# A change to a kernel

A Trainium2 kernel in Tile for eight cores. Each change is traced through the code before it is run; then its result is given, and at the end why.

## The inputs

From the reference program:

~~~python
D_MODEL = 2048
BATCH = 1
SEQ = 256
DEPTH = 1
CHUNK = 64
Q_BLOCK = 128
D_CONV = D_MODEL // 2
D_ATTN = D_MODEL - D_CONV
N_HEADS = 8
HEAD_DIM = D_ATTN // N_HEADS // 2
V_DIM = 2 * HEAD_DIM
CONV_WIDTH = 31
N_GROUPS = 4
EXPERTS_PER_GROUP = 8
N_EXPERTS = N_GROUPS * EXPERTS_PER_GROUP
TOP_K = 2
D_EXPERT = 512
D_Q = N_HEADS * 2 * HEAD_DIM
D_V = N_HEADS * V_DIM
D_IN = 2 * D_CONV + 2 * D_Q + D_V
EPS = 1e-6
kernel_name = "hymba_conformer_diffattn_hiermoe_block"
_drawn_inputs = setup_float32
def setup_float32(seed: int = 0) -> dict:
    key = jax.random.key(0)
    ks = jax.random.split(key, 24)
    nrm = lambda k, shape, s: jax.random.normal(k, shape, jnp.float32) * s
    L = DEPTH
    return {
        "x": nrm(ks[0], (BATCH, SEQ, D_MODEL), 1.0),
        "norm1_g": 1.0 + nrm(ks[1], (L, D_MODEL), 0.02),
        "w_in": nrm(ks[2], (L, D_MODEL, D_IN), D_MODEL ** -0.5),
        "conv_dw_kernel": nrm(ks[3], (L, CONV_WIDTH, D_CONV), CONV_WIDTH ** -0.5),
        "conv_dw_bias": nrm(ks[4], (L, D_CONV), 0.02),
        "conv_ln_g": 1.0 + nrm(ks[5], (L, D_CONV), 0.02),
        "conv_ln_b": nrm(ks[6], (L, D_CONV), 0.02),
        "q_norm_g": 1.0 + nrm(ks[7], (L, 2, HEAD_DIM), 0.02),
        "k_norm_g": 1.0 + nrm(ks[8], (L, 2, HEAD_DIM), 0.02),
        "lambda_q1": nrm(ks[9], (L, HEAD_DIM), 0.1),
        "lambda_k1": nrm(ks[10], (L, HEAD_DIM), 0.1),
        "lambda_q2": nrm(ks[11], (L, HEAD_DIM), 0.1),
        "lambda_k2": nrm(ks[12], (L, HEAD_DIM), 0.1),
        "subln_g": 1.0 + nrm(ks[13], (L, V_DIM), 0.02),
        "w_out": nrm(ks[14], (L, D_CONV + D_V, D_MODEL), (D_CONV + D_V) ** -0.5),
        "norm2_g": 1.0 + nrm(ks[15], (L, D_MODEL), 0.02),
        "w_group": nrm(ks[16], (L, D_MODEL, N_GROUPS), D_MODEL ** -0.5),
        "b_group": nrm(ks[17], (L, N_GROUPS), 0.01),
        "w_router": nrm(ks[18], (L, N_GROUPS, D_MODEL, EXPERTS_PER_GROUP), D_MODEL ** -0.5),
        "b_router": nrm(ks[19], (L, N_GROUPS, EXPERTS_PER_GROUP), 0.01),
        "w_gate": nrm(ks[20], (L, N_EXPERTS, D_MODEL, D_EXPERT), D_MODEL ** -0.5),
        "w_up": nrm(ks[21], (L, N_EXPERTS, D_MODEL, D_EXPERT), D_MODEL ** -0.5),
        "w_down": nrm(ks[22], (L, N_EXPERTS, D_EXPERT, D_MODEL), D_EXPERT ** -0.5),
    }
def setup_float32(seed=0):
    import zlib
    import numpy as np
    out = dict(_drawn_inputs(seed))
    spreads = {}
    factors = {'conv_ln_g': 7.878,
     'lambda_q1': 2.862,
     'lambda_k1': 4.396,
     'b_group': 26.112,
     'b_router': 15.378,
     'conv_ln_b': 6.842,
     'q_norm_g': 5.19,
     'k_norm_g': 4.46,
     'lambda_k2': 3.823,
     'subln_g': 7.346,
     'norm2_g': 3.041}
    for name, (base, spread) in spreads.items():
        noise = np.random.default_rng([zlib.crc32(name.encode()), seed]).standard_normal(out[name].shape)
        drawn = base * np.exp(spread * noise) if base else spread * noise
        out[name] = __import__('jax').numpy.asarray(drawn.astype(out[name].dtype))
    for name, factor in factors.items():
        out[name] = (out[name] * factor).astype(out[name].dtype)
    return out
def setup_inputs():
    return {k: jnp.asarray(v).astype(jnp.bfloat16) for k, v in setup_float32(0).items()}
~~~

## The kernel

This version passes the check below.

~~~python
import concourse.bass as bass
from concourse import mybir
from concourse.libnrt import PhysicalAddress
from concourse.replica_groups import get_dma_mask_from_physical, logical_to_physical_core_id
ALL = ("core_a", "core_b", "hbm")
BF = mybir.dt.bfloat16
F16 = mybir.dt.float16
F32 = mybir.dt.float32
OP = mybir.AluOpType
AF = mybir.ActivationFunctionType
AX = mybir.AxisListType
EPS = 1e-6
LAM0 = 0.2
BIG = 1e30
GROUPS = [list(range(8))]
C = 64
NL = 50
NR = 20
DEPTH = 4
def input_shard_spec():
    return {
        "conv_dw_kernel": (None, None, ALL),
        "conv_dw_bias": (None, ALL),
        "conv_ln_g": (None, ALL),
        "conv_ln_b": (None, ALL),
        "w_out": (None, None, ALL),
        "norm2_g": (None, ALL),
        "w_group": (None, ALL, None),
        "w_router": (None, None, ALL, None),
        "w_gate": (None, ALL, None, None),
        "w_up": (None, ALL, None, None),
        "w_down": (None, None, None, ALL),
    }
def kernel(tc, ins, outs):
    nc = tc.nc
    V, S, G, T = nc.vector, nc.scalar, nc.gpsimd, nc.tensor
    out = outs[0]
    def allgather(every, mine, pattern="R p f -> S p R f"):
        with tc.collective(replica_groups=GROUPS, shared_outs=[every], sems=1) as cc:
            (recv,) = cc.sems
            inc = cc.remote_dma_broadcast_einops(every, mine, remote_sem=recv, repeat=pattern)
            cc.wait_inc(recv, inc, acquire=[every])
    with (
        tc.sbuf_pool(name="wts", bufs=1) as wpool,
        tc.sbuf_pool(name="keep", bufs=1) as keep,
        tc.psum_pool(name="psA", bufs=2) as ps_tp,
        tc.psum_pool(name="psB", bufs=4) as ps_mm,
        tc.psum_pool(name="psC", bufs=1) as ps_acc,
    ):
        def bank(name, dt=F32, n=512):
            return ps_mm.tile([128, n], dt, name=name, tag="mm")
        def tbank(name, dt=F32, n=512):
            return ps_tp.tile([128, n], dt, name=name, tag="tp")
        identf = keep.tile([128, 128], F32, name="identf")
        identh = keep.tile([128, 128], F16, name="identh")
        identb = keep.tile([128, 128], BF, name="identb")
        onesf = keep.tile([128, 128], F32, name="onesf")
        mhalf = keep.tile([128, 8], F32, name="mhalf")
        tri = keep.tile([128, 128], F16, name="tri")
        onesh = keep.tile([128, 128], F16, name="onesh")
        iota_s = keep.tile([128, C], F16, name="iota_s")
        iota_p = keep.tile([128, 1], F32, name="iota_p")
        xs = keep.tile([128, 2, 256], BF, name="xs")
        h = keep.tile([128, 2, 256], F32, name="h")
        g2 = keep.tile([128, 256], BF, name="g2")
        rb = keep.tile([128, 36], F32, name="rb")
        all2a = keep.tile([128, 8, 74], F32, name="all2a")
        m2r = keep.tile([128, 2, 37], F32, name="m2r")
        mine2 = keep.tile([128, 2, 256], BF, name="mine2")
        def warm_pe(n):
            pw = tbank("pw", n=256)
            for _ in range(n):
                T.matmul(pw[:, 0:128], identb[:], identb[:], start=True, stop=True)
        ep_pool = tc.sbuf_pool(name="ep", bufs=1)
        ET = mybir.EngineType
        with ep_pool as ep, tc.manual_schedule(engines={ET.PE, ET.DVE, ET.Activation, ET.Pool}):
            wo = ep.tile([128, 16, 256], BF, name="wo")
            qk = ep.tile([128, 2, 256], F32, name="qk")
            qsq = ep.tile([128, 2, 4, 64], F32, name="qsq")
            qT = ep.tile([128, 2, 256], F32, name="qT")
            kT = ep.tile([128, 256], F32, name="kT")
            qss = ep.tile([128, 2, 4], F32, name="qss")
            qrs = ep.tile([128, 2, 4], F32, name="qrs")
            vt = ep.tile([128, 2, 128], F16, name="vt")
            hpad = ep.tile([128, 286], F16, name="hpad")
            thb = ep.tile([128, 256], F32, name="thb")
            yc = ep.tile([128, 2, 256], F32, name="yc")
            z = ep.tile([128, 256], F32, name="z")
            thz = ep.tile([128, 256], F32, name="thz")
            allc = ep.tile([128, 8, 256], F16, name="allc")
            nm = ep.tile([128, 2, 2], F32, name="nm")
            se = ep.tile([128, 2, 2], F32, name="se")
            pr = [ep.tile([128, 2, 128], F32, name="pr0"), ep.tile([128, 2, 256], F32, name="pr1")]
            am = [ep.tile([128, 128], F16, name="am0"), ep.tile([128, 256], F16, name="am1")]
            with tc.sbuf_pool(name="early1", bufs=1, side="right") as e1:
                x = e1.tile([128, 2, 2048], BF, name="x")
                win = e1.tile([128, 16, 5, 128], BF, name="win")
                xh = [e1.tile([128, 256], F16, name=f"xh{i}") for i in range(16)]
                xl = [e1.tile([128, 256], F16, name=f"xl{i}") for i in range(16)]
                for hf in range(2):
                    for t in range(2):
                        hs = slice(hf * 1024, hf * 1024 + 1024)
                        nc.sync.dma_start(out=x[:, t, hs], in_=ins["x"][0, t * 128 : (t + 1) * 128, hs])
                prm = ep.tile([53, 128], BF, name="prm")
                G.dma_start(out=prm[0:16, :], in_=ins["norm1_g"][0].rearrange("(k c) -> k c", c=128))
                nc.scalar.dma_start(out=prm[16:47, :], in_=ins["conv_dw_kernel"][0])
                G.dma_start(out=prm[47:48, :], in_=ins["conv_dw_bias"][:, :])
                nc.scalar.dma_start(out=prm[48:49, :], in_=ins["conv_ln_g"][:, :])
                G.dma_start(out=prm[49:50, :], in_=ins["conv_ln_b"][:, :])
                nc.scalar.dma_start(out=prm[50:51, :], in_=ins["subln_g"][:, :])
                G.memset(onesf[:], 1.0)
                G.affine_select(out=identf[:], in_=onesf[:], pattern=[[-1, 128]], compare_op=OP.is_equal, fill=0.0, base=0, channel_multiplier=1)
                G.dma_start(out=prm[51:53, :], in_=ins["norm2_g"][0].rearrange("(k c) -> k c", c=128))
                G.memset(mhalf[:], -0.5)
                gqkb = ep.tile([128, 256], BF, name="gqkb")
                pid_s = nc.sync.partition_id()
                wsrc = ins["w_in"][0].rearrange("(k p) c -> p k c", p=128)
                for j in (1, 0, 2, 3, 4):
                    if j == 2:
                        nc.sync.dma_start(out=gqkb[:, 0:128], in_=ins["q_norm_g"][0].flatten().partition_broadcast(128))
                        nc.sync.dma_start(out=gqkb[:, 128:256], in_=ins["k_norm_g"][0].flatten().partition_broadcast(128))
                    nc.sync.dma_start(out=win[:, :, j, :], in_=wsrc[:, :, bass.ds(pid_s * 128 + j * 1024, 128)])
                wosrc = ins["w_out"][0].rearrange("(k p) c -> p k c", p=128)
                for i in range(2):
                    nc.sync.dma_start(out=wo[:, i * 8 : i * 8 + 8, :], in_=wosrc[:, i * 8 : i * 8 + 8, :])
                nc.sync.dma_start(
                    out=xs[:], in_=ins["x"][0].rearrange("(t p) c -> p t c", p=128)[:, :, bass.ds(pid_s * 256, 256)]
                )
                pid_v = nc.vector.partition_id()
                V.tensor_copy(out=onesh[:], in_=onesf[:])
                V.tensor_copy(out=identb[:], in_=identf[:])
                V.tensor_copy(out=identh[:], in_=identf[:])
                warm = ep.tile([128, 1], F32, name="warm")
                S.activation(out=warm[:], in_=onesf[:, 0:1], func=AF.Exp)
                ss1 = ep.tile([128, 2, 2], F32, name="ss1")
                rs1 = ep.tile([128, 2], F32, name="rs1")
                jA = h[:].rearrange("p a b -> p (a b)").bitcast(BF)
                jV = qk[:].rearrange("p a b -> p (a b)").bitcast(BF)
                for hf in range(2):
                    hs = slice(hf * 1024, hf * 1024 + 1024)
                    S.activation(out=jA, in_=x[:, 0, hs], func=AF.Square, accum_out=ss1[:, 0, hf : hf + 1])
                    V.scalar_tensor_tensor(out=jV, in0=x[:, 1, hs], scalar=1.0, in1=x[:, 1, hs], op0=OP.mult, op1=OP.mult, accum_out=ss1[:, 1, hf : hf + 1])
                V.tensor_tensor(out=rs1[:], in0=ss1[:, :, 0], in1=ss1[:, :, 1], op=OP.add)
                V.tensor_scalar(out=rs1[:], in0=rs1[:], scalar1=1.0 / 2048, scalar2=EPS, op0=OP.mult, op1=OP.add)
                G.tensor_tensor(out=rs1[:], in0=rs1[:], in1=mhalf[:, 0:2], op=OP.pow)
                lamb = ep.tile([128, 4, 64], BF, name="lamb")
                for i, n in enumerate(("lambda_q1", "lambda_k1", "lambda_q2", "lambda_k2")):
                    nc.scalar.dma_start(out=lamb[:, i, :], in_=ins[n][0].partition_broadcast(128))
                warm_pe(24)
                pps = tbank("pps", BF, 54)
                T.transpose(pps[:, 0:53], prm[:], identb[0:53, 0:53])
                pt = ep.tile([128, 53], F32, name="pt")
                V.tensor_copy(out=pt[:], in_=pps[:, 0:53])
                cdiag = ep.tile([128, 31, 128], BF, name="cdiag")
                for j in range(10, 14):
                    V.tensor_scalar(out=cdiag[:, j, :], in0=identb[:], scalar1=pt[:, 16 + j : 17 + j], scalar2=None, op0=OP.mult)
                dhi = ep.tile([128, 2, 128], BF, name="dhi")
                dlo = ep.tile([128, 2, 128], BF, name="dlo")
                for t in range(2):
                    V.tensor_scalar(out=dhi[:, t, :], in0=identf[:], scalar1=rs1[:, t : t + 1], scalar2=None, op0=OP.mult)
                    V.scalar_tensor_tensor(out=dlo[:, t, :], in0=identf[:], scalar=rs1[:, t : t + 1], in1=dhi[:, t, :], op0=OP.mult, op1=OP.subtract)
                for j in range(14, 20):
                    V.tensor_scalar(out=cdiag[:, j, :], in0=identb[:], scalar1=pt[:, 16 + j : 17 + j], scalar2=None, op0=OP.mult)
                wrb = ep.tile([128, 2, 36], BF, name="wrb")
                wrg = ep.tile([128, 2, 36], F32, name="wrg")
                rbb = ep.tile([128, 36], BF, name="rbb")
                mq = ep.tile([128, 128], BF, name="mq")
                mk = ep.tile([128, 256], BF, name="mk")
                G.dma_start(out=g2[:], in_=ins["norm2_g"][0].partition_broadcast(128))
                G.dma_start(out=wrb[:, :, 0:4], in_=ins["w_group"][0].rearrange("(k p) c -> p k c", p=128))
                G.memset(mq[:], 0.0)
                G.memset(mq[0:1, 0:64], 1.0)
                G.memset(mk[:], 0.0)
                G.memset(mk[0:1, 192:256], -BIG)
                G.memset(hpad[:, 0:30], 0.0)
                G.memset(qT[:], 0.0)
                for k in range(2):
                    G.dma_start(
                        out=wrb[:, k, 4:36].rearrange("p (g c) -> p g c", g=4),
                        in_=ins["w_router"][0, :, k * 128 : (k + 1) * 128, :].rearrange("g p c -> p g c"),
                    )
                G.dma_start(out=rbb[:, 0:4], in_=ins["b_group"][0].partition_broadcast(128))
                G.dma_start(out=rbb[:, 4:36], in_=ins["b_router"][0].flatten().partition_broadcast(128))
                for j in range(10):
                    G.tensor_scalar(out=cdiag[:, j, :], in0=identb[:], scalar1=pt[:, 16 + j : 17 + j], scalar2=None, op0=OP.mult)
                pb_ = bank("pb_", n=256)
                pa_ = bank("pa_", n=256)
                def conv_proj(k):
                    for m, o in ((1, pb_), (0, pa_)):
                        T.matmul(o[:], win[:, k, m, :], xh[k][:], start=k == 0, stop=k == 15)
                for k2 in range(8):
                    xp = tbank("xp") if k2 % 4 < 2 else ps_acc.tile([128, 512], F32, name="xp", tag=f"acc{k2 % 2}")
                    for kk in range(2):
                        k = 2 * k2 + kk
                        for t in range(2):
                            o = xp[:, kk * 256 + t * 128 : kk * 256 + (t + 1) * 128]
                            T.matmul(o, x[:, t, k * 128 : (k + 1) * 128], dhi[:, t, :], start=True, stop=False)
                            T.matmul(o, x[:, t, k * 128 : (k + 1) * 128], dlo[:, t, :], start=False, stop=True)
                    for kk in range(2):
                        k = 2 * k2 + kk
                        S.mul(out=xh[k][:], in_=xp[:, kk * 256 : (kk + 1) * 256], mul=pt[:, k : k + 1])
                    for kk in range(2):
                        k = 2 * k2 + kk
                        V.scalar_tensor_tensor(out=xl[k][:], in0=xp[:, kk * 256 : (kk + 1) * 256], scalar=pt[:, k : k + 1], in1=xh[k][:], op0=OP.mult, op1=OP.subtract)
                    if k2 >= 2:
                        conv_proj(2 * k2 - 4)
                        conv_proj(2 * k2 - 3)
                for k in range(12, 16):
                    conv_proj(k)
                S.activation(out=thb[:], in_=pb_[:], func=AF.Tanh, scale=0.5)
                for j in range(20, 31):
                    V.tensor_scalar(out=cdiag[:, j, :], in0=identb[:], scalar1=pt[:, 16 + j : 17 + j], scalar2=None, op0=OP.mult)
                V.scalar_tensor_tensor(out=hpad[:, 30:286], in0=thb[:], scalar=1.0, in1=pa_[:], op0=OP.add, op1=OP.mult)
                pq = [bank("pq0", n=256), bank("pq1", n=256)]
                def proj(j, t, ks, lo):
                    src = xl if lo else xh
                    for k in ks:
                        T.matmul(
                            pq[j][:, t * 128 : (t + 1) * 128], src[k][:, t * 128 : (t + 1) * 128], win[:, k, 2 + j, :],
                            start=k == 0 and not lo, stop=k == 15 and lo,
                        )
                G.affine_select(out=tri[:], in_=onesh[:], pattern=[[1, 128]], compare_op=OP.is_gt, fill=0.0, base=0, channel_multiplier=-1)
                G.iota(iota_s[:], pattern=[[1, C]], base=0, channel_multiplier=0, allow_small_or_imprecise_dtypes=True)
                G.iota(iota_p[0:64, :], pattern=[[0, 1]], base=0, channel_multiplier=1, allow_small_or_imprecise_dtypes=True)
                G.iota(iota_p[64:128, :], pattern=[[0, 1]], base=0, channel_multiplier=1, allow_small_or_imprecise_dtypes=True)
                proj(0, 0, range(16), False)
                pc = bank("pc", n=256)
                for j in range(31):
                    T.matmul(pc[:], cdiag[:, j, :], hpad[:, j : j + 256], start=j == 0, stop=j == 30)
                S.activation(out=yc[:, 0, :], in_=pc[:], func=AF.Identity, scale=0.5, bias=pt[:, 47:48])
                S.activation(out=yc[:, 1, :], in_=yc[:, 0, :], func=AF.Square)
                proj(0, 0, range(16), True)
                proj(0, 1, range(16), False)
                pst = tbank("pst", n=4)
                for s in range(2):
                    for t in range(2):
                        T.matmul(pst[:, 2 * s + t : 2 * s + t + 1], yc[:, s, t * 128 : (t + 1) * 128], onesf[:, 0:1], start=True, stop=True)
                st_m = ep.tile([128, 4], F32, name="st_m")
                st_a = ep.tile([128, 8, 4], F32, name="st_a")
                S.mul(out=st_m[:], in_=pst[:], mul=1.0 / 1024)
                allgather(st_a[:], st_m[:])
                proj(0, 1, range(16), True)
                lnh = ep.tile([128, 2], F32, name="lnh")
                V.tensor_scalar(out=lnh[:], in0=pt[:, 48:50], scalar1=0.5, scalar2=None, op0=OP.mult)
                sg8 = ep.tile([128, 1], F32, name="sg8")
                V.tensor_scalar(out=sg8[:], in0=pt[:, 50:51], scalar1=1.0 - LAM0, scalar2=None, op0=OP.mult)
                gqk = ep.tile([128, 256], F32, name="gqk")
                V.tensor_scalar(out=gqk[:, 0:128], in0=gqkb[:, 0:128], scalar1=0.125, scalar2=None, op0=OP.mult)
                V.tensor_copy(out=gqk[:, 128:256], in_=gqkb[:, 128:256])
                def qk_square(j):
                    S.activation(out=qsq[:, j].rearrange("p a b -> p (a b)"), in_=pq[j][:], func=AF.Square)
                    V.tensor_reduce(out=qss[:, j, :], in_=qsq[:, j], axis=AX.X, op=OP.add)
                    V.tensor_scalar(out=qss[:, j, :], in0=qss[:, j, :], scalar1=1.0 / 64, scalar2=EPS, op0=OP.mult, op1=OP.add)
                    G.tensor_tensor(out=qrs[:, j, :], in0=qss[:, j, :], in1=mhalf[:, 0:4], op=OP.pow)
                    V.tensor_tensor(
                        out=qk[:, j, :].rearrange("p (t c) -> p t c", t=2),
                        in0=pq[j][:].rearrange("p (t c) -> p t c", t=2),
                        in1=gqk[:, j * 128 : (j + 1) * 128].unsqueeze(1).to_broadcast([128, 2, 128]),
                        op=OP.mult,
                    )
                def qk_scale(j):
                    V.tensor_tensor(
                        out=qk[:, j, :].rearrange("p (a b) -> p a b", b=64),
                        in0=qk[:, j, :].rearrange("p (a b) -> p a b", b=64),
                        in1=qrs[:, j, :].unsqueeze(2).to_broadcast([128, 4, 64]),
                        op=OP.mult,
                    )
                qk_square(0)
                proj(1, 0, range(16), False)
                proj(1, 0, range(16), True)
                proj(1, 1, range(16), False)
                qk_scale(0)
                pqk = tbank("pqk")
                def qk_transpose(j):
                    for t in range(2):
                        T.transpose(pqk[:, j * 256 + t * 128 : j * 256 + (t + 1) * 128], qk[:, j, t * 128 : (t + 1) * 128], identf[:])
                mine_c = ep.tile([128, 256], F16, name="mine_c")
                mine_a = ep.tile([128, 256], F16, name="mine_a")
                st = ep.tile([128, 4], F32, name="st")
                m2 = ep.tile([128, 2], F32, name="m2")
                var = ep.tile([128, 2], F32, name="var")
                lrs = ep.tile([128, 4], F32, name="lrs")
                V.tensor_reduce(out=st[:], in_=st_a[:].rearrange("p r c -> p c r"), axis=AX.X, op=OP.add)
                V.tensor_tensor(out=m2[:], in0=st[:, 0:2], in1=st[:, 0:2], op=OP.mult)
                V.scalar_tensor_tensor(out=var[:], in0=st[:, 2:4], scalar=EPS, in1=m2[:], op0=OP.add, op1=OP.subtract)
                G.tensor_tensor(out=lrs[:, 0:2], in0=var[:], in1=mhalf[:, 0:2], op=OP.pow)
                V.scalar_tensor_tensor(out=lrs[:, 2:4], in0=st[:, 0:2], scalar=-1.0, in1=lrs[:, 0:2], op0=OP.mult, op1=OP.mult)
                qk_transpose(0)
                pln = bank("pln")
                for i in range(4):
                    T.matmul(pln[:, i * 128 : (i + 1) * 128], lrs[:, i : i + 1].to_broadcast([128, 128]), identf[:], start=True, stop=True)
                proj(1, 1, range(16), True)
                V.tensor_copy(out=qT[0:64, 0, :], in_=pqk[0:64, 0:256])
                V.tensor_copy(out=qT[64:128, 1, :], in_=pqk[64:128, 0:256])
                qk_square(1)
                V.tensor_tensor(out=z[:], in0=yc[:, 0, :], in1=pln[:, 0:256], op=OP.mult)
                V.tensor_tensor(out=z[:], in0=z[:], in1=pln[:, 256:512], op=OP.add)
                qk_scale(1)
                S.activation(out=thz[:], in_=z[:], func=AF.Tanh, scale=lnh[:, 0:1], bias=lnh[:, 1:2])
                V.tensor_scalar(out=z[:], in0=z[:], scalar1=lnh[:, 0:1], scalar2=lnh[:, 1:2], op0=OP.mult, op1=OP.add)
                V.scalar_tensor_tensor(out=mine_c[:], in0=thz[:], scalar=1.0, in1=z[:], op0=OP.add, op1=OP.mult)
                allgather(allc[:], mine_c[:])
                pv = bank("pv", n=256)
                for t in range(2):
                    for k in range(16):
                        T.matmul(pv[:, t * 128 : (t + 1) * 128], xh[k][:, t * 128 : (t + 1) * 128], win[:, k, 4, :], start=k == 0, stop=k == 15)
                qk_transpose(1)
                S.copy(out=kT[:], in_=pqk[:, 256:512])
                S.copy(out=vt[:].rearrange("p t c -> p (t c)"), in_=pv[:])
            with tc.sbuf_pool(name="mid", bufs=1, side="right", reuse_waits="tile") as e2:
                alla = e2.tile([128, 8, 256], F16, name="alla")
                hT = e2.tile([128, 2, 256], F32, name="hT")
                hsq = e2.tile([128, 2, 256], F32, name="hsq")
                ps_s = [bank("ps_s0", n=256), bank("ps_s1")]
                for t in range(2):
                    n = 128 * (t + 1)
                    for r in range(2):
                        T.matmul(ps_s[t][:, r * n : (r + 1) * n], qT[:, r, t * 128 : (t + 1) * 128], kT[:, 0:n], start=True, stop=False)
                        T.matmul(ps_s[t][:, r * n : (r + 1) * n], mq[:], mk[:, 256 - n : 256], start=False, stop=True)
                phT = [ps_acc.tile([128, 256], F32, name=f"phT{d}", tag=f"acc{d}") for d in range(2)]
                def out_T(s, al, first):
                    for d in range(2):
                        ds_ = slice(d * 128, (d + 1) * 128)
                        for r in range(8):
                            T.matmul(phT[d][:], wo[:, s * 8 + r, ds_], al[:, r, :], start=first and r == 0, stop=not first and r == 7)
                            if first and r == 0:
                                for t in range(2):
                                    T.matmul(phT[d][:, t * 128 : (t + 1) * 128], xs[:, t, ds_], identb[:], start=False, stop=False, skip_group_check=True)
                def out_N(t, s, al, first):
                    for r in range(8):
                        T.matmul(ph[t][:], al[:, r, t * 128 : (t + 1) * 128], wo[:, s * 8 + r, :], start=first and r == 0, stop=not first and r == 7)
                out_T(0, allc, True)
                lamp = ep.tile([128, 2, 64], F32, name="lamp")
                lv = lamb[:].rearrange("p (a b) c -> p a b c", b=2)
                V.tensor_tensor(out=lamp[:], in0=lv[:, :, 0, :], in1=lv[:, :, 1, :], op=OP.mult)
                lsum = ep.tile([128, 2], F32, name="lsum")
                V.tensor_reduce(out=lsum[:], in_=lamp[:], axis=AX.X, op=OP.add)
                lexp = ep.tile([128, 2], F32, name="lexp")
                S.activation(out=lexp[:], in_=lsum[:], func=AF.Exp)
                nlam = ep.tile([128, 1], F32, name="nlam")
                for t in range(2):
                    n = 128 * (t + 1)
                    V.tensor_reduce(out=nm[:, t, :], in_=ps_s[t][:].rearrange("p (r n) -> p r n", r=2), axis=AX.X, op=OP.max, negate=True)
                    if t == 0:
                        V.scalar_tensor_tensor(out=nlam[:], in0=lexp[:, 1:2], scalar=-LAM0, in1=lexp[:, 0:1], op0=OP.add, op1=OP.subtract)
                    for r in range(2):
                        S.activation(out=pr[t][:, r, :], in_=ps_s[t][:, r * n : (r + 1) * n], func=AF.Exp, bias=nm[:, t, r : r + 1], accum_out=se[:, t, r : r + 1])
                for t in range(2):
                    V.reciprocal(out=se[:, t, :], in_=se[:, t, :])
                    V.tensor_tensor(out=se[:, t, 1:2], in0=se[:, t, 1:2], in1=nlam[:], op=OP.mult)
                    V.tensor_scalar(out=pr[t][:, 0, :], in0=pr[t][:, 0, :], scalar1=se[:, t, 0:1], scalar2=None, op0=OP.mult)
                    V.scalar_tensor_tensor(out=am[t][:], in0=pr[t][:, 1, :], scalar=se[:, t, 1:2], in1=pr[t][:, 0, :], op0=OP.mult, op1=OP.add)
                for k in range(2):
                    V.tensor_scalar(out=wrg[:, k, :], in0=wrb[:, k, :], scalar1=pt[:, 51 + k : 52 + k], scalar2=None, op0=OP.mult)
                V.tensor_copy(out=rb[:], in_=rbb[:])
                pat = tbank("pat", F16, 384)
                T.transpose(pat[:, 0:128], am[0][:], identh[:])
                T.transpose(pat[:, 128:256], am[1][:, 0:128], identh[:])
                T.transpose(pat[:, 256:384], am[1][:, 128:256], identh[:])
                aT = ep.tile([128, 3, 128], F16, name="aT")
                V.tensor_copy(out=aT[:].rearrange("p a b -> p (a b)"), in_=pat[:])
                po = bank("po", n=256)
                T.matmul(po[:, 0:128], aT[:, 0, :], vt[:, 0, :], start=True, stop=True)
                T.matmul(po[:, 128:256], aT[:, 1, :], vt[:, 0, :], start=True, stop=False)
                T.matmul(po[:, 128:256], aT[:, 2, :], vt[:, 1, :], start=False, stop=True)
                ph = [bank(f"ph{t}", n=256) for t in range(2)]
                for t in range(2):
                    out_N(t, 0, allc, True)
                oss = ep.tile([128, 2], F32, name="oss")
                ors = ep.tile([128, 2], F32, name="ors")
                on = ep.tile([128, 2, 128], F16, name="on")
                jk1 = ep.tile([128, 128], F32, name="jk1")
                for t in range(2):
                    S.activation(out=jk1[:], in_=po[:, t * 128 : (t + 1) * 128], func=AF.Square, accum_out=oss[:, t : t + 1])
                V.tensor_scalar(out=oss[:], in0=oss[:], scalar1=1.0 / 128, scalar2=EPS, op0=OP.mult, op1=OP.add)
                G.tensor_tensor(out=ors[:], in0=oss[:], in1=mhalf[:, 0:2], op=OP.pow)
                pot = tbank("pot", F16, 256)
                for t in range(2):
                    V.tensor_scalar(out=on[:, t, :], in0=po[:, t * 128 : (t + 1) * 128], scalar1=ors[:, t : t + 1], scalar2=None, op0=OP.mult)
                    T.transpose(pot[:, t * 128 : (t + 1) * 128], on[:, t, :], identh[:])
                S.mul(out=mine_a[:], in_=pot[:], mul=sg8[:])
                allgather(alla[:], mine_a[:])
                out_T(1, alla, False)
                out_N(0, 1, alla, False)
                V.tensor_copy(out=hT[:, 0, :], in_=phT[0][:])
                S.activation(out=hsq[:, 0, :], in_=phT[0][:], func=AF.Square)
                V.tensor_copy(out=hT[:, 1, :], in_=phT[1][:])
                S.activation(out=hsq[:, 1, :], in_=phT[1][:], func=AF.Square)
                plg = tbank("plg", n=74)
                for t in range(2):
                    tt = slice(t * 128, (t + 1) * 128)
                    for d in range(2):
                        T.matmul(plg[:, t * 37 : t * 37 + 36], hT[:, d, tt], wrg[:, d, :], start=d == 0, stop=d == 1)
                    for d in range(2):
                        T.matmul(plg[:, t * 37 + 36 : t * 37 + 37], hsq[:, d, tt], onesf[:, 0:1], start=d == 0, stop=d == 1)
                V.tensor_tensor(out=h[:, 0, :], in0=ph[0][:], in1=xs[:, 0, :], op=OP.add)
                V.tensor_tensor(out=mine2[:, 0, :], in0=h[:, 0, :], in1=g2[:], op=OP.mult)
                V.tensor_copy(out=m2r[:].rearrange("p t c -> p (t c)"), in_=plg[:])
                allgather(all2a[:], m2r[:].rearrange("p t c -> p (t c)"))
                out_N(1, 1, alla, False)
                for t in range(2):
                    if t == 1:
                        V.tensor_tensor(out=h[:, t, :], in0=ph[t][:], in1=xs[:, t, :], op=OP.add)
                        V.tensor_tensor(out=mine2[:, t, :], in0=h[:, t, :], in1=g2[:], op=OP.mult)
        wr_pool = tc.sbuf_pool(name="wtsR", bufs=1, side="right", reuse_waits="tile")
        with wr_pool as wrp, tc.sbuf_pool(name="late", bufs=1, reuse_waits="tile") as lp:
            wp = []
            dmas = []
            def wload(dst_shape, src):
                i = len(wp)
                pool, slot = (wrp, i) if NL <= i < NL + NR else (wpool, i % (NL + NR))
                w = pool.tile(dst_shape, BF, name=f"w{slot}", tag=f"w{slot}")
                ins_ = nc.sync.dma_start(out=w[:], in_=src)
                if i >= DEPTH:
                    tc.add_manual_dep(
                        ins_.ins, dmas[i - DEPTH],
                        mybir.DependencyInfo(mybir.DependencyClass.Sync, mybir.DependencyReason.DATA), reason="bounded load queue",
                    )
                dmas.append(ins_.ins.name)
                wp.append(w)
            for e in range(4):
                for name in ("w_gate", "w_up"):
                    src = ins[name][0, e].rearrange("(k p) c -> p k c", p=128)
                    for kk in range(8):
                        wload([128, 2, 512], src[:, 2 * kk : 2 * kk + 2, :])
            dsrc = ins["w_down"][0].rearrange("(r l) (k p) c -> l p r k c", l=4, p=128)
            for l in range(4):
                for r in range(8):
                    wload([128, 4, 256], dsrc[l][:, r])
            all2 = lp.tile([128, 8, 512], BF, name="all2")
            allgather(all2[:], mine2[:].rearrange("p t c -> p (t c)"))
            a2f = all2a[:].rearrange("p r (t c) -> p t c r", t=2)
            L = lp.tile([128, 2, 37], F32, name="L")
            V.tensor_reduce(out=L[:, :, 36], in_=a2f[:, :, 36, :], axis=AX.X, op=OP.add)
            v2 = lp.tile([128, 2], F32, name="v2")
            rs2 = lp.tile([128, 2], F32, name="rs2")
            V.tensor_scalar(out=v2[:], in0=L[:, :, 36], scalar1=1.0 / 2048, scalar2=EPS, op0=OP.mult, op1=OP.add)
            G.tensor_tensor(out=rs2[:], in0=v2[:], in1=mhalf[:, 0:2], op=OP.pow)
            for t in range(2):
                V.tensor_reduce(out=L[:, t, 0:36], in_=a2f[:, t, 0:36, :], axis=AX.X, op=OP.add)
            lg = lp.tile([128, 2, 36], F32, name="lg")
            for t in range(2):
                V.scalar_tensor_tensor(out=lg[:, t, :], in0=L[:, t, 0:36], scalar=rs2[:, t : t + 1], in1=rb[:], op0=OP.mult, op1=OP.add)
            gm = lp.tile([128, 2], F32, name="gm")
            V.tensor_reduce(out=gm[:], in_=lg[:, :, 0:4], axis=AX.X, op=OP.max)
            gd = lp.tile([128, 2, 4], F32, name="gd")
            V.tensor_tensor(out=gd[:], in0=lg[:, :, 0:4], in1=gm[:].unsqueeze(2).to_broadcast([128, 2, 4]), op=OP.subtract)
            ge = lp.tile([128, 2, 4], F32, name="ge")
            S.activation(out=ge[:], in_=gd[:], func=AF.Exp)
            gs = lp.tile([128, 2], F32, name="gs")
            V.tensor_reduce(out=gs[:], in_=ge[:], axis=AX.X, op=OP.add)
            pen = lp.tile([128, 2, 4], F32, name="pen")
            V.tensor_scalar(out=pen[:], in0=gd[:], scalar1=0.0, scalar2=-BIG, op0=OP.is_lt, op1=OP.mult)
            em = lp.tile([128, 2, 32], F32, name="em")
            for t in range(2):
                V.tensor_tensor(
                    out=em[:, t, :].rearrange("p (a b) -> p a b", b=8),
                    in0=lg[:, t, 4:36].rearrange("p (a b) -> p a b", b=8),
                    in1=pen[:, t, :].unsqueeze(2).to_broadcast([128, 4, 8]),
                    op=OP.add,
                )
            m8 = lp.tile([128, 2, 8], F32, name="m8")
            for t in range(2):
                V.max(out=m8[:, t, :], in_=em[:, t, :])
            sel = lp.tile([128, 2, 32], F16, name="sel")
            exd = lp.tile([128, 2, 33], F32, name="exd")
            for t in range(2):
                V.tensor_scalar(out=sel[:, t, :], in0=em[:, t, :], scalar1=m8[:, t, 1:2], scalar2=None, op0=OP.is_ge)
                V.tensor_scalar(out=exd[:, t, 0:32], in0=em[:, t, :], scalar1=m8[:, t, 0:1], scalar2=None, op0=OP.subtract)
            V.tensor_tensor(out=exd[:, :, 32], in0=m8[:, :, 1], in1=m8[:, :, 0], op=OP.subtract)
            ex = lp.tile([128, 2, 33], F32, name="ex")
            S.activation(out=ex[:], in_=exd[:], func=AF.Exp)
            den = lp.tile([128, 2], F32, name="den")
            V.scalar_tensor_tensor(out=den[:], in0=ex[:, :, 32], scalar=1.0, in1=gs[:], op0=OP.add, op1=OP.mult)
            V.reciprocal(out=den[:], in_=den[:])
            ppos = tbank("ppos", n=64)
            T.matmul(ppos[:, 0:32], tri[:], sel[:, 0, :], start=True, stop=True)
            T.matmul(ppos[:, 32:64], tri[:], sel[:, 1, :], start=True, stop=False)
            T.matmul(ppos[:, 32:64], onesh[:], sel[:, 0, :], start=False, stop=True)
            pcb = lp.tile([128, 2, 2, 32], F32, name="pcb")
            V.scalar_tensor_tensor(out=pcb[:, :, 0, :], in0=ppos[:].rearrange("p (t c) -> p t c", t=2), scalar=1.0, in1=sel[:], op0=OP.add, op1=OP.mult)
            V.tensor_scalar(out=pcb[:, :, 0, :], in0=pcb[:, :, 0, :], scalar1=-1.0, scalar2=None, op0=OP.add)
            for t in range(2):
                V.scalar_tensor_tensor(out=pcb[:, t, 1, :], in0=ex[:, t, 0:32], scalar=den[:, t : t + 1], in1=sel[:, t, :], op0=OP.mult, op1=OP.mult)
            pown = lp.tile([128, 2, 2, 4], F16, name="pown")
            V.tensor_copy(out=pown[:], in_=pcb[:, :, :, bass.ds(pid_v * 4, 4)])
            pg = lp.tile([128, 2, 4, C], F16, name="pg")
            oh = lp.tile([128, 2, 4, C], F16, name="oh")
            for t in range(2):
                V.tensor_tensor(
                    out=oh[:, t], in0=iota_s[:].unsqueeze(1).to_broadcast([128, 4, C]),
                    in1=pown[:, t, 0, :].unsqueeze(2).to_broadcast([128, 4, C]), op=OP.is_equal,
                )
                V.tensor_scalar(out=pg[:, t], in0=oh[:, t], scalar1=rs2[:, t : t + 1], scalar2=None, op0=OP.mult)
            tg = lp.tile([128, 16, 256], BF, name="tg", tag="tg")
            for k2 in range(8):
                pt_ = bank("ptg")
                for kk in range(2):
                    for t in range(2):
                        T.matmul(
                            pt_[:, kk * 256 : (kk + 1) * 256],
                            all2[:, k2, t * 256 + kk * 128 : t * 256 + (kk + 1) * 128],
                            pg[:, t].rearrange("p e s -> p (e s)"),
                            start=t == 0,
                            stop=t == 1,
                        )
                if k2 % 2:
                    S.copy(out=tg[:, 2 * k2 : 2 * k2 + 2, :].rearrange("p a b -> p (a b)"), in_=pt_[:])
                else:
                    V.tensor_copy(out=tg[:, 2 * k2 : 2 * k2 + 2, :].rearrange("p a b -> p (a b)"), in_=pt_[:])
            pcT = lp.tile([32, 256], F16, name="pcT")
            ppc = tbank("ppc", n=256)
            for t in range(2):
                T.transpose(ppc[0:32, t * 128 : (t + 1) * 128], pcb[:, t, 0, :], identf[:])
            S.copy(out=pcT[:], in_=ppc[0:32, :])
            sc = lp.tile([128, 16, 256], BF, name="sc")
            bcs = lp.tile([128, 4, C], F32, name="bcs")
            def build_sc(i):
                pb = bank("pb", n=256) if i % 2 else tbank("pb", n=256)
                for u in range(2):
                    b0 = 8 * (i % 4) + i // 4 + 4 * u
                    T.matmul(pb[u * 64 : (u + 1) * 64, :], identh[0:32, b0 : b0 + 1].to_broadcast([32, 64]), pcT[:], start=True, stop=True)
                V.tensor_scalar(out=sc[:, i, :], in0=pb[:], scalar1=iota_p[:], scalar2=None, op0=OP.is_equal)
            def build_bcs():
                pbc = bank("pbc", n=256)
                for e in range(4):
                    for t in range(2):
                        T.matmul(pbc[:, e * C : (e + 1) * C], pown[:, t, 1, e : e + 1].to_broadcast([128, 128]), oh[:, t, e, :], start=t == 0, stop=t == 1)
                S.copy(out=bcs[:].rearrange("p e s -> p (e s)"), in_=pbc[:])
            acc = [ps_acc.tile([128, 256], F32, name=f"accm{t}", tag=f"acc{t}") for t in range(2)]
            hid = lp.tile([128, 4, 4 * C], BF, name="hid")
            hall = [lp.tile([128, 8, 4 * C], BF, name=f"hall{l}") for l in range(4)]
            sg = lp.tile([128, 2, 4 * C], F32, name="sg")
            ysb = lp.tile([128, 8, 256], BF, name="ysb")
            def gate_up(e, sc_from=-1):
                pgu = bank("pgu")
                for m in range(2):
                    for j in range(4):
                        if sc_from >= 0 and j == 0:
                            for i in range(4):
                                build_sc(sc_from + m * 4 + i)
                        for k in range(16):
                            T.matmul(
                                pgu[:, m * 256 + j * C : m * 256 + (j + 1) * C],
                                wp[e * 16 + m * 8 + k // 2][:, k % 2, j * 128 : (j + 1) * 128],
                                tg[:, k, e * C : (e + 1) * C],
                                start=k == 0,
                                stop=k == 15,
                            )
                S.activation(out=sg[:, e % 2, :], in_=pgu[:, 0:256], func=AF.Silu)
                V.tensor_tensor(
                    out=sg[:, e % 2, :].rearrange("p (j s) -> p j s", j=4), in0=sg[:, e % 2, :].rearrange("p (j s) -> p j s", j=4),
                    in1=bcs[:, e, :].unsqueeze(1).to_broadcast([128, 4, C]), op=OP.mult,
                )
                V.tensor_tensor(out=hid[:, e, :], in0=sg[:, e % 2, :], in1=pgu[:, 256:512], op=OP.mult)
                allgather(hall[e][:], hid[:, e, :])
            def down(q):
                l, i = divmod(q, 4)
                py = bank("py", n=256)
                for j in range(4):
                    for u in range(2):
                        r = 2 * i + u
                        T.matmul(py[u * 64 : (u + 1) * 64, :], hall[l][:, r, j * C : (j + 1) * C], wp[64 + l * 8 + r][:, j, :], start=j == 0, stop=j == 3)
                if i % 2:
                    S.copy(out=ysb[:, q % 8, :], in_=py[:])
                else:
                    V.tensor_copy(out=ysb[:, q % 8, :], in_=py[:])
            def scatter(q):
                for t in range(2):
                    T.matmul(acc[t][:], sc[:, q, t * 128 : (t + 1) * 128], ysb[:, q % 8, :], start=q == 0, stop=q == 15)
            with tc.manual_schedule(engines={ET.PE, ET.DVE, ET.Activation}):
                build_bcs()
                gate_up(0)
                gate_up(1, 0)
                gate_up(2, 8)
                gate_up(3)
                for q in range(16):
                    down(q)
                    if q in (4, 8, 12):
                        for p in range(q - 4, q):
                            scatter(p)
                    if q == 14:
                        scatter(12)
                        scatter(13)
                    if q == 15:
                        scatter(14)
                scatter(15)
            fin = lp.tile([128, 2, 256], BF, name="fin")
            fall = lp.tile([128, 2, 8, 256], BF, name="fall", tag="tg")
            G.memset(fall[:], 0.0)
            for t in range(2):
                V.tensor_tensor(out=fin[:, t, :], in0=acc[t][:], in1=h[:, t, :], op=OP.add)
            with tc.collective(replica_groups=GROUPS, shared_outs=[fall[:]], sems=2) as cc:
                for arm in tc.SwitchCoreId([ET.Pool]):
                    rank = arm.logical % 8
                    phys = [logical_to_physical_core_id(arm.logical - rank + r, arm.node_id_4) for r in range(8)]
                    root = PhysicalAddress.from_phys(phys[0], node_id=arm.node_id_4)
                    if rank == 0:
                        cc.wait_entry_barrier(synchronizes=[fall[:]])
                    for t in range(2):
                        if rank:
                            cc.remote_dma(
                                fall[:, t, rank, :], fin[:, t, :], remote_sem=cc.sems[t], pid=root.pnc, routing_id=root.rid,
                                dma_engine_mask=get_dma_mask_from_physical(phys[rank], phys[0]),
                            )
                        else:
                            G.tensor_copy(out=fall[:, t, 0, :], in_=fin[:, t, :])
                    if rank == 0:
                        inc = sum(get_dma_mask_from_physical(p, phys[0]).bit_count() for p in phys[1:])
                        for t in range(2):
                            cc.wait_inc(cc.sems[t], inc, acquire=[fall[:, t]])
            for t in range(2):
                nc.sync.dma_start(
                    out=out[0, t * 128 : (t + 1) * 128, :].rearrange("p (r c) -> p r c", r=8),
                    in_=fall[:, t],
                )
~~~

## The check

Each version is built for the chip and then run in the instruction-level simulator with its race detector on. The run must end, and the outputs must be finite and agree with the reference within bounds. A version can fail by a data race, a semaphore race, a deadlock, NaN or inf, wrong values, a read of memory that it has not written, or a refusal by the build. The simulator fills memory that was never written with NaN and refuses most reads of bytes that still belong to an earlier tile. Tile gives a tile its slot at its first write; tiles of one tag take their slots in the order in which the code first writes them, while other ready work may be reordered; a deadlock over slots is found when the kernel is built.

## Change 1, to the kernel above

~~~diff
--- before.py
+++ after.py
@@ -424,9 +424,10 @@
                     for kk in range(8):
                         wload([128, 2, 512], src[:, 2 * kk : 2 * kk + 2, :])
             dsrc = ins["w_down"][0].rearrange("(r l) (k p) c -> l p r k c", l=4, p=128)
-            for l in range(4):
-                for r in range(8):
-                    wload([128, 4, 256], dsrc[l][:, r])
+            dq = [(l, r) for l in range(4) for r in range(8)]
+            n_early = NL + NR + 16 - 64
+            for l, r in dq[:n_early]:
+                wload([128, 4, 256], dsrc[l][:, r])
             all2 = lp.tile([128, 8, 512], BF, name="all2")
             allgather(all2[:], mine2[:].rearrange("p t c -> p (t c)"))
             a2f = all2a[:].rearrange("p r (t c) -> p t c r", t=2)
@@ -482,6 +483,14 @@
             V.tensor_scalar(out=pcb[:, :, 0, :], in0=pcb[:, :, 0, :], scalar1=-1.0, scalar2=None, op0=OP.add)
             for t in range(2):
                 V.scalar_tensor_tensor(out=pcb[:, t, 1, :], in0=ex[:, t, 0:32], scalar=den[:, t : t + 1], in1=sel[:, t, :], op0=OP.mult, op1=OP.mult)
+            mx = lp.tile([128, 1], F32, name="mx")
+            mxf = lp.tile([1, 1], F32, name="mxf")
+            mxi = lp.tile([1, 1], mybir.dt.int32, name="mxi")
+            V.tensor_reduce(out=mx[:], in_=pcb[:, :, 0, :], axis=AX.XY, op=OP.max)
+            pmx = tbank("pmx", n=128)
+            T.transpose(pmx[0:1, :], mx[:], identf[:])
+            V.tensor_reduce(out=mxf[:], in_=pmx[0:1, :], axis=AX.X, op=OP.max)
+            V.tensor_copy(out=mxi[:], in_=mxf[:])
             pown = lp.tile([128, 2, 2, 4], F16, name="pown")
             V.tensor_copy(out=pown[:], in_=pcb[:, :, :, bass.ds(pid_v * 4, 4)])
             pg = lp.tile([128, 2, 4, C], F16, name="pg")
@@ -515,23 +524,30 @@
             S.copy(out=pcT[:], in_=ppc[0:32, :])
             sc = lp.tile([128, 16, 256], BF, name="sc")
             bcs = lp.tile([128, 4, C], F32, name="bcs")
-            def build_sc(i):
+            def build_sc(i, slot=None, base=None):
                 pb = bank("pb", n=256) if i % 2 else tbank("pb", n=256)
                 for u in range(2):
                     b0 = 8 * (i % 4) + i // 4 + 4 * u
                     T.matmul(pb[u * 64 : (u + 1) * 64, :], identh[0:32, b0 : b0 + 1].to_broadcast([32, 64]), pcT[:], start=True, stop=True)
-                V.tensor_scalar(out=sc[:, i, :], in0=pb[:], scalar1=iota_p[:], scalar2=None, op0=OP.is_equal)
-            def build_bcs():
+                V.tensor_scalar(out=sc[:, i if slot is None else slot, :], in0=pb[:], scalar1=(iota_p if base is None else base)[:], scalar2=None, op0=OP.is_equal)
+            def build_bcs(dst):
                 pbc = bank("pbc", n=256)
                 for e in range(4):
                     for t in range(2):
                         T.matmul(pbc[:, e * C : (e + 1) * C], pown[:, t, 1, e : e + 1].to_broadcast([128, 128]), oh[:, t, e, :], start=t == 0, stop=t == 1)
-                S.copy(out=bcs[:].rearrange("p e s -> p (e s)"), in_=pbc[:])
+                S.copy(out=dst[:].rearrange("p e s -> p (e s)"), in_=pbc[:])
             acc = [ps_acc.tile([128, 256], F32, name=f"accm{t}", tag=f"acc{t}") for t in range(2)]
             hid = lp.tile([128, 4, 4 * C], BF, name="hid")
             hall = [lp.tile([128, 8, 4 * C], BF, name=f"hall{l}") for l in range(4)]
             sg = lp.tile([128, 2, 4 * C], F32, name="sg")
             ysb = lp.tile([128, 8, 256], BF, name="ysb")
+            def swiglu(pgu, scale, e, dst):
+                S.activation(out=sg[:, e % 2, :], in_=pgu[:, 0:256], func=AF.Silu)
+                V.tensor_tensor(
+                    out=sg[:, e % 2, :].rearrange("p (j s) -> p j s", j=4), in0=sg[:, e % 2, :].rearrange("p (j s) -> p j s", j=4),
+                    in1=scale[:, e, :].unsqueeze(1).to_broadcast([128, 4, C]), op=OP.mult,
+                )
+                V.tensor_tensor(out=hid[:, dst, :], in0=sg[:, e % 2, :], in1=pgu[:, 256:512], op=OP.mult)
             def gate_up(e, sc_from=-1):
                 pgu = bank("pgu")
                 for m in range(2):
@@ -547,12 +563,7 @@
                                 start=k == 0,
                                 stop=k == 15,
                             )
-                S.activation(out=sg[:, e % 2, :], in_=pgu[:, 0:256], func=AF.Silu)
-                V.tensor_tensor(
-                    out=sg[:, e % 2, :].rearrange("p (j s) -> p j s", j=4), in0=sg[:, e % 2, :].rearrange("p (j s) -> p j s", j=4),
-                    in1=bcs[:, e, :].unsqueeze(1).to_broadcast([128, 4, C]), op=OP.mult,
-                )
-                V.tensor_tensor(out=hid[:, e, :], in0=sg[:, e % 2, :], in1=pgu[:, 256:512], op=OP.mult)
+                swiglu(pgu, bcs, e, e)
                 allgather(hall[e][:], hid[:, e, :])
             def down(q):
                 l, i = divmod(q, 4)
@@ -568,14 +579,73 @@
             def scatter(q):
                 for t in range(2):
                     T.matmul(acc[t][:], sc[:, q, t * 128 : (t + 1) * 128], ysb[:, q % 8, :], start=q == 0, stop=q == 15)
+            bcf = lp.tile([128, 4, C], F32, name="bcf")
+            posr = lp.tile([128, 2, 4], F16, name="posr")
+            ipr = lp.tile([128, 1], F32, name="ipr")
+            tgf = ysb[:].rearrange("p a b -> p (a b)").rearrange("p (k s) -> p k s", s=C)
+            def overflow(rnd):
+                V.tensor_scalar(out=posr[:], in0=pown[:, :, 0, :], scalar1=float(-C * rnd), scalar2=None, op0=OP.add)
+                V.tensor_scalar(out=ipr[:], in0=iota_p[:], scalar1=float(C * rnd), scalar2=None, op0=OP.add)
+                for t in range(2):
+                    V.tensor_tensor(
+                        out=oh[:, t], in0=iota_s[:].unsqueeze(1).to_broadcast([128, 4, C]),
+                        in1=posr[:, t, :].unsqueeze(2).to_broadcast([128, 4, C]), op=OP.is_equal,
+                    )
+                    V.tensor_scalar(out=pg[:, t], in0=oh[:, t], scalar1=rs2[:, t : t + 1], scalar2=None, op0=OP.mult)
+                build_bcs(bcf)
+                for l in range(4):
+                    for k in range(16):
+                        ptf = bank("ptf", n=C)
+                        for t in range(2):
+                            T.matmul(
+                                ptf[:], all2[:, k // 2, t * 256 + (k % 2) * 128 : t * 256 + (k % 2) * 128 + 128], pg[:, t, l, :],
+                                start=t == 0, stop=t == 1,
+                            )
+                        V.tensor_copy(out=tgf[:, k, :], in_=ptf[:])
+                    pgf = bank("pgf")
+                    for m, name in ((0, "w_gate"), (1, "w_up")):
+                        wsrc_ = ins[name][0, l].rearrange("(k p) c -> p k c", p=128)
+                        for j in range(4):
+                            wb = hall[1 + j % 2][:].rearrange("p a b -> p (a b)").rearrange("p (k c) -> p k c", c=128)
+                            nc.scalar.dma_start(out=wb, in_=wsrc_[:, :, j * 128 : (j + 1) * 128])
+                            for k in range(16):
+                                T.matmul(pgf[:, m * 256 + j * C : m * 256 + (j + 1) * C], wb[:, k, :], tgf[:, k, :], start=k == 0, stop=k == 15)
+                    swiglu(pgf, bcf, l, 1)
+                    allgather(hall[3][:], hid[:, 1, :])
+                    for i in range(4):
+                        wb = hall[1 + i % 2][:].rearrange("p a b -> p (a b)").rearrange("p (u k c) -> p u k c", u=2, k=4)
+                        for u in range(2):
+                            nc.scalar.dma_start(out=wb[:, u], in_=dsrc[l][:, 2 * i + u])
+                        py = bank("pyf", n=256)
+                        for u in range(2):
+                            for j in range(4):
+                                T.matmul(py[u * 64 : (u + 1) * 64, :], hall[3][:, 2 * i + u, j * C : (j + 1) * C], wb[:, u, j, :], start=j == 0, stop=j == 3)
+                        S.copy(out=sc[:, 0, :], in_=py[:])
+                        build_sc(l * 4 + i, 1, ipr)
+                        pa = bank("paf")
+                        for t in range(2):
+                            T.matmul(pa[:, t * 256 : (t + 1) * 256], sc[:, 1, t * 128 : (t + 1) * 128], sc[:, 0, :], start=True, stop=True)
+                        V.tensor_tensor(
+                            out=h[:].rearrange("p t c -> p (t c)"), in0=h[:].rearrange("p t c -> p (t c)"), in1=pa[:], op=OP.add,
+                        )
             with tc.manual_schedule(engines={ET.PE, ET.DVE, ET.Activation}):
-                build_bcs()
+                build_bcs(bcs)
                 gate_up(0)
+            over = nc.values_load(mxi[0:1, 0:1], engines=[ET.PE, ET.DVE, ET.Activation, ET.Pool, ET.SP])
+            with tc.If(over >= C):
+                for rnd in range(1, 4):
+                    overflow(rnd)
+            for l, r in dq[n_early:]:
+                wload([128, 4, 256], dsrc[l][:, r])
+            with tc.manual_schedule(engines={ET.PE, ET.DVE, ET.Activation}):
                 gate_up(1, 0)
                 gate_up(2, 8)
                 gate_up(3)
+                fall = lp.tile([128, 2, 8, 256], BF, name="fall", tag="tg")
                 for q in range(16):
                     down(q)
+                    if q == 1:
+                        V.memset(fall[:], 0.0)
                     if q in (4, 8, 12):
                         for p in range(q - 4, q):
                             scatter(p)
@@ -586,8 +656,6 @@
                         scatter(14)
                 scatter(15)
             fin = lp.tile([128, 2, 256], BF, name="fin")
-            fall = lp.tile([128, 2, 8, 256], BF, name="fall", tag="tg")
-            G.memset(fall[:], 0.0)
             for t in range(2):
                 V.tensor_tensor(out=fin[:, t, :], in0=acc[t][:], in1=h[:, t, :], op=OP.add)
             with tc.collective(replica_groups=GROUPS, shared_outs=[fall[:]], sems=2) as cc:
~~~

### Trace

1. Inventory, in diff order.
 - Hunk 1: `w_down` loads split; `n_early` = 50+20+16-64 = 22, so loads 64..85 stay early and ten (86..95) move.
 - Hunk 2: new `mx`, `mxf`, `mxi`, and PSUM tile `pmx` of tag `tp`.
 - Hunk 3: `build_sc` takes a slot and a base; `build_bcs` takes a destination; `swiglu` is split out.
 - Hunk 4: `gate_up` calls `swiglu(pgu, bcs, e, e)`.
 - Hunk 5: `bcf`, `posr`, `ipr`, `tgf` (a view of `ysb`), `overflow`, a register load, `tc.If(over >= C)`, the ten late loads, and `fall` with `V.memset` at q == 1.
 - Hunk 6: the old `fall` tile and `G.memset` go.

2. Load slots. Loads 0..49 use `wpool` w0..w49, loads 50..69 use `wrp`, and load 70 onward uses `i % 70`. Load 70 takes w0 and load 85 takes w15; load 86 takes w16 and load 95 takes w25. Both shapes hold 1024 bf16 elements, 2048 B. `wp[64 + l * 8 + r]` still meets the (l, r) order, since `dq` lists l outermost and is cut into two consecutive parts.

3. Can the sync queue stick before the If? Loads 70..85 wait for the readers of `wp[0..15]`. Those are `wp[e * 16 + m * 8 + k // 2]` with e = 0: indices 0..7 for gate, 8..15 for up. All belong to `gate_up(0)`, which stands before the If. It needs loads 0..15, `tg` and `bcs`, none of which needs SP beyond the If. Load 86 would need `gate_up(1)`, which is after the If, and 86 is exactly the first load moved behind it. The boundary of 22 is the right one.

4. The late loads precede `gate_up(1, 0)` in the code while w16..w25 are read by it. Does the order make a cycle? The loads run on SP; `gate_up(1)` reads `wp[16..31]`, loaded earlier, and waits for no late load. The manual dependency on `dmas[i - DEPTH]` for i = 86 names load 82, which `gate_up(0)` permits. The first reader of load 86 is `down` with l = 2, r = 6, after `gate_up(3)`. No cycle.

5. Overflow test. `pcb[:, :, 0, :]` is [128,2,32] fp32 and written in full, with -1 for unselected; `axis=AX.XY` leaves [128,1]. The transpose takes [128,1] with `identf` [128,128] into `pmx[0:1, :]`, fp32 into PSUM. VectorE reads [1,128] of PSUM, giving `mxf` [1,1], then int32. Each reads one tensor, and small integers are exact in fp32. `pmx` is released by its reduce before `ppc` or a later `tp` tile needs the second turn.

6. Do all cores take the same arm? `pcb` follows from `all2a`, gathered on every core, and covers all 32 experts, before the core's own slice is cut by `pid_v`. `wrg` shards were already summed through the gather. The maximum is therefore common, and collectives inside the arm are entered by all or none.

7. Is the arm taken? 256 tokens times two choices over 32 experts averages 16 per expert; the condition needs position 64 or more, that is 65 tokens on one expert. The kernel above keeps only positions 0..63 in `iota_s` and passes, so a large overflow is unlikely. The arm is expected to be skipped. The register load names PE, DVE, Activation, Pool and SP, the engines that issue in the arm. Whether the builder takes a collective within an If is not settled by the printed lines.

8. Arm contents, by shape. `wb` is hall viewed [128,16,128], matching `wsrc_[:, :, j*128:...]`; the down view is [128,2,4,256], matching `dsrc[l][:, r]`, [128,4,256]. `tgf` is 8*256 = 2048 = [32 k, 64] and k < 16 is used. `build_sc(l * 4 + i, 1, ipr)` gives b0 = 8i + l + 4u, the row of expert l on core 2i+u. `pa` holds two closed 256-column groups in one bank. In round 1, `posr` shifts by -64 and `ipr` by +64, consistent. Nothing there breaks a hardware rule. The arm adds into `h`, which `fin` reads later.

9. Does the arm, or skipping it, spoil what follows? `oh` and `pg` are overwritten, but their later readers are only in the arm: `tg` and `bcs` were made before. `hid[:, 1]` and hall[1] to hall[3] are rewritten by `gate_up(1..3)`. `sc` slots 0 and 1 are rebuilt by `build_sc(0)` and `build_sc(1)`; sc_from 0 covers slots 0..7, sc_from 8 covers 8..15. `ysb` slot q % 8 is written by `down(q)` before `scatter(q)`. With the arm skipped none of these is read unwritten.

10. `fall` shares tag `tg`: 16*256*2 = 8192 B, and 2*8*256*2 = 8192 B. Its first write is `V.memset` after `down(1)`. The last `tg` readers are the matmuls of `gate_up(3)`, earlier in PE's order. DVE waits for PE there; PE's earlier work needs only DVE instructions already ahead of the memset. No circle.

11. The memset moved from Pool to DVE. The collective still declares `shared_outs=[fall[:]]`, and rank 0 runs `cc.wait_entry_barrier(synchronizes=[fall[:]])`; both name the bytes the memset writes, and `G.tensor_copy` is a tracked write to the same tile. The cross-engine wait follows from those accesses. Every core still writes all of `fall` before its output DMA.

12. Space, 32 B rounding. `wpool` 102400 and `wrp` 40960. `keep`: 9696. Old late pool: `all2`, `tg`, `sc` 24576; `hall` 16384; `ysb` 4096; `hid`, `sg` 4096; `bcs`, `pg`, `oh`, `fin` 4096; the rest about 2944; 56192 in all. New: three at 32, `bcf` 1024, `posr` and `ipr` 64, together 1184. Total 102400+40960+9696+57376 = 210432. The Trainium skill, on SBUF, gives about 208 KiB usable, 212992; about 2560 B remain. It fits, though closely.

13. Weighing. No certain fault was found. The riskiest new access is the DVE memset of `fall` in `tg`'s slot, closed by its place after `gate_up(3)`. Slot deadlock at the If is closed by `n_early = NL + NR + 16 - 64`. The remaining doubt is a builder refusal around collectives in the If. The forecast is a pass.

Verdict before the run: it passes the check (chance of passing: 75 in 100).

### Result

The version passed the check.

## Why change 1 passed

A near version read memory that it had not written, or went out of bounds:

~~~text
concourse.bass_interp.WorkerFailure: Worker process crashed during simulation: 2 (exit code 1), 3 (exit code 1), 4 (exit code 1), 5 (exit code 1), 6 (exit code 1), 7 (exit code 1)
Worker 2 raised RuntimeError: Attempt to read data for sbuf tensor fall_5558 (id: 248) accessed memory that's potentially conflicting with
- tg_1141 (line 504, id: 223)
(The other workers' errors are in this exception's `raised`, and on stderr.)
~~~

From that version to this one:

~~~diff
--- before.py
+++ after.py
@@ -642,6 +642,9 @@
                 gate_up(2, 8)
                 gate_up(3)
+                fall = lp.tile([128, 2, 8, 256], BF, name="fall", tag="tg")
                 for q in range(16):
                     down(q)
+                    if q == 1:
+                        V.memset(fall[:], 0.0)
                     if q in (4, 8, 12):
                         for p in range(q - 4, q):
@@ -654,5 +657,4 @@
                 scatter(15)
             fin = lp.tile([128, 2, 256], BF, name="fin")
-            fall = lp.tile([128, 2, 8, 256], BF, name="fall", tag="tg")
             for t in range(2):
                 V.tensor_tensor(out=fin[:, t, :], in0=acc[t][:], in1=h[:, t, :], op=OP.add)
~~~

The likeliest place to break was `fall`. It takes `tg`'s slot through `tag="tg"`, and a tile receives its slot at its first write. On ranks other than 0 the only later uses are reads and sends: `cc.remote_dma(fall[:, t, rank, :], ...)` names the peer's copy as destination, and every core finally runs `nc.sync.dma_start(..., in_=fall[:, t])`. Only rank 0 has a local `G.tensor_copy` into it.

The line that keeps this right is `V.memset(fall[:], 0.0)`. It is a local write of all 2·8·256 elements on every core, so the slot passes from `tg` to `fall` and the output DMA reads written bytes. It stands after `gate_up(3)`, the last code reading `tg`, so Tile can order it behind those matmuls.

The near version has `fall` without any memset. Its message says that a read of `fall_5558` met bytes potentially conflicting with `tg_1141`; the workers listed are 2 to 7. The read is likely the output DMA, which the message does not name. The differing lines are just the tile's place and that memset. The rule, that most reads of bytes that still belong to an earlier tile are refused, comes from the check and the message.

On a chip. No chip run of this version is shown, and a pass in the simulator leaves that open.

The trace in hindsight. The forecast was right. Steps 10 and 11 decided it: the slot shared with `tg` and the memset that writes all of `fall` on every core; step 10 gives its order after `gate_up(3)`.

Step 12's sums hold on a recount: the printed `keep` tiles come to 9696 B with the 32 B rounding, and the total to 210432 B.

Step 7 is false in calling all five named engines "the engines that issue in the arm". No printed line of `overflow` issues on SP: its weight loads are `nc.scalar.dma_start`, and the `nc.sync` loads of `wload` stand outside the If. The forecast did not rest on this.

The pass settles that the build takes the collective inside `tc.If` and that space suffices. Step 7's skipped arm stays a guess, so the arm's arithmetic is not run as far as the print shows.

To carry over. When a tile that reuses another tile's tag is filled mainly by remote writes, check that every core still writes locally, before its first local read, the bytes it reads that no remote write fills there, and that this write follows the old tile's last reader.
